# A change to a kernel

A Trainium2 kernel in raw Bass. Each change is traced through the code before it is run; then its result is given, and at the end why.

## The inputs

From the reference program:

~~~python
D_MODEL = 1024
BATCH = 1
SEQ = 512
DEPTH = 2
HEAD_DIM = 64
N_EVEN = (DEPTH + 1) // 2
N_ODD = DEPTH // 2
NORM_EPS = 1e-6
D_FF = ((8 * D_MODEL // 3 + 255) // 256) * 256
POOL_WINDOWS = (2, 4, 8, 16)
POOL_GROUPS = len(POOL_WINDOWS)
POOL_WIDTH = D_MODEL // 4
POOL_GC = POOL_WIDTH // POOL_GROUPS
ATTN_Q_HEADS = (3 * D_MODEL // 4) // HEAD_DIM
ATTN_KV_HEADS = ATTN_Q_HEADS // 3
GQA_GROUP = ATTN_Q_HEADS // ATTN_KV_HEADS
WINDOW = 128
ATTN_BLOCK = 128
ROPE_THETA = 10000.0
EVEN_IN = POOL_WIDTH + (ATTN_Q_HEADS + 2 * ATTN_KV_HEADS) * HEAD_DIM
EVEN_MIX = POOL_WIDTH + ATTN_Q_HEADS * HEAD_DIM
CONV_CH = D_MODEL // 2
CONV_K = 31
SSM_INNER = D_MODEL
SSM_HEAD_DIM = 64
SSM_HEADS = SSM_INNER // SSM_HEAD_DIM
SSM_GROUPS = 4
SSM_STATE = 128
SSM_CONV = 4
SSM_CHUNK = 128
SSM_XBC = SSM_INNER + 2 * SSM_GROUPS * SSM_STATE
ODD_IN = 2 * CONV_CH + SSM_INNER + SSM_XBC + 2 * SSM_HEADS
ODD_MIX = CONV_CH + SSM_INNER
GRID_W = 64
Q_BLOCK = 128
EPS = 1e-6
def setup_inputs(seed=0):
    out = dict(first_inputs(seed))
    for name, value in second_inputs(seed + 1).items():
        if name != "x":
            out[name + "_2"] = value
    return out
def setup_inputs(seed=0):
    import zlib
    import numpy as np
    out = dict(_drawn_inputs(seed))
    spreads = {}
    factors = {'ev_sink': 8.0,
     'cv_ln_b': 4.383,
     'ssm_conv_b': 2.782,
     'q_norm_g_2': 7.412,
     'k_norm_g_2': 7.501,
     'q_a_norm_g_2': 5.779}
    for name, (base, spread) in spreads.items():
        noise = np.random.default_rng([zlib.crc32(name.encode()), seed]).standard_normal(out[name].shape)
        drawn = base * np.exp(spread * noise) if base else spread * noise
        out[name] = jnp.asarray(drawn.astype(out[name].dtype))
    for name, factor in factors.items():
        out[name] = (out[name] * factor).astype(out[name].dtype)
    return out
~~~

## The kernel

This version passes the check below. Parts that the changes do not touch are left out, as marked.

~~~python
from contextlib import ExitStack
import concourse.bass as bass
import numpy as np
from concourse import mybir
P = 128
S = 512
D = 1024
KD = D // P
F = 2816
NF = F // P
EPS = 1e-6
RING = 4
AHEAD = 3
OPEN = 3
DOWN = (8, 8, 6)
ACCS = 4
STAT, SPREAD = 4, 5
SCORES, TURNED, HEADS = 4, 6, 7
F2 = 4096
NH = F2 // 2 // P
HD = 64
NEG = -1e30
POOL_W, Q_HEADS, KV_HEADS = 256, 12, 4
EVEN_PAIRS = [(0, 3), (1, 4), (2, 5), (6, 9), (7, 10), (8, 11)]
EVEN_ORDER = [("lin", 0), ("lin", 1), ("lin", 2), ("lin", 3), ("grp", 0), ("grp", 1), ("rot", 2)]
# ... lines 26 to 30 left out
SH, SG, SN = 16, 4, 128
ODD_LINS = 2 * CONV_T + 16 + 1 + 8
LOG_TERMS = 7
QR, KR = 3, 2
RAWS = 5
QK = 96
# ... lines 37 to 40 left out
class Counts:
    def __init__(self):
        self.blocks = 0
        self.tiles = 0
        self.hidden = 0
        self.sums = 0
        self.squares = 0
        self.norms = 0
        self.xr = 0
        self.xn = 0
        self.units = 0
        self.heads = 0
        self.marks = {}
    def at(self, name):
        return self.marks.get(name, 0)
    def copy(self):
        k = Counts()
        k.blocks, k.tiles, k.hidden, k.sums, k.squares = self.blocks, self.tiles, self.hidden, self.sums, self.squares
        k.norms, k.xr, k.xn, k.units, k.heads = self.norms, self.xr, self.xn, self.units, self.heads
        k.marks = dict(self.marks)
        return k
    def add(self, name, n):
        self.marks[name] = self.at(name) + n
# ... lines 64 to 72 left out
def build(nc, t, stop=99):
    with ExitStack() as ctx:
# ... lines 75 to 84 left out
        xh = sb("xh", [P, KD, S], F32R)
        xl = sb("xl", [P, KD, S], F32R)
# ... lines 87 to 90 left out
        meancol = sb("meancol", [P, 6])
        gains = sb("gains", [P, 20, KD])
        stat = sb("stat", [P, 2, 48])
        red = sb("red", [P, 3, 8])
        sq = sb("sq", [P, 2, S])
        sqsum = sb("sqsum", [P, S])
# ... lines 97 to 103 left out
        e_tab, e_wg, e_small, e_nsink, e_pw, e_u, e_a, e_qk, e_v, m_hi, m_lo = over(
# ... lines 105 to 122 left out
        b_tab, b_small, c_hi, c_lo, b_qk, b_va, krot, _, b_q, b_k, b_vb = over(
# ... lines 124 to 132 left out
        bank = [ctx.enter_context(nc.psum_tensor(f"bank{i}", [P, S], F32)) for i in range(8)]
# ... lines 134 to 136 left out
        w_rounded, w_rest = sem("w_rounded"), sem("w_rest")
        blocks_done, acc_drained = sem("blocks_done"), sem("acc_drained")
        silu_done, hh_done, hl_done = sem("silu_done"), sem("hh_done"), sem("hl_done")
        y_squared, sum_used = sem("y_squared"), sem("sum_used")
# ... lines 141 to 150 left out
        pooled, pool_rounded, pool_split = sem("pooled"), sem("pool_rounded"), sem("pool_split")
        scores_ready, rowmax_ready, probs_ready = sem("scores_ready"), sem("rowmax_ready"), sem("probs_ready")
        probs_scaled, probs_turned, turned_copied = sem("probs_scaled"), sem("probs_turned"), sem("turned_copied")
        attended, head_rounded, head_split = sem("attended"), sem("head_rounded"), sem("head_split")
# ... lines 155 to 167 left out
        def rest_done(g):
            return RING + g + 1
# ... lines 170 to 193 left out
        def products(pe, out, slot, hi, lo, first, last):
            for k in range(len(hi)):
                wh, wl = w_hi[:, slot, k * P:(k + 1) * P], w_lo[:, slot, k * P:(k + 1) * P]
                pe.matmul(out, wh, hi[k], start=first and k == 0, stop=False)
                pe.matmul(out, wh, lo[k], start=False, stop=False)
                mm = pe.matmul(out, wl, hi[k], start=False, stop=last and k == len(hi) - 1)
            mm.then_inc(blocks_done, 1)
        def sum_squares(pe, src, first, mean=0, to=STAT):
            for n in range(4):
                mm = pe.matmul(bank[to][:, n:n + 1], src[:, n * P:(n + 1) * P], meancol[:, mean:mean + 1],
                               start=first and n == 0, stop=True, skip_group_check=True)
            mm.then_inc(squares_summed, 1)
        def spread(pe, c, to=SPREAD):
            pe.wait_ge(rstd_ready, c.norms + 1)
            for n in range(4):
                mm = pe.matmul(bank[to][:, n * P:(n + 1) * P], stat[:, 1, n:n + 1].to_broadcast([P, P]),
                               ident[:], start=True, stop=True)
            mm.then_inc(spread_ready, 1)
        def std(act, c, n, source=STAT):
            act.wait_ge(squares_summed, c.squares + n)
            act.activation(stat[:, 0, 0:4], bank[source][:, 0:4], ACT.Sqrt, bias=EPS).then_inc(std_ready, 1)
        def rstd(dve, c):
            dve.wait_ge(std_ready, c.at("std") + 1)
            dve.reciprocal(stat[:, 1, 0:4], stat[:, 0, 0:4]).then_inc(rstd_ready, 1)
            dve.wait_ge(spread_ready, c.norms + 1)
# ... lines 219 to 233 stand in the diff
            def scaled(k):
                if k >= 2:
# ... lines 236 to 289 left out
        def part(pe, out, slot, k, hi, lo, first, last):
            wh, wl = w_hi[:, slot, k * P:(k + 1) * P], w_lo[:, slot, k * P:(k + 1) * P]
            pe.matmul(out, wh, hi, start=first, stop=False)
            pe.matmul(out, wh, lo, start=False, stop=False)
            return pe.matmul(out, wl, hi, start=False, stop=last)
        def pre_pe(pe, c):
            B, T = c.blocks, c.tiles
            for j in range(OPEN):
                pe.wait_ge(acc_drained, acc_free(T + j))
            pe.wait_ge(w_rest, rest_done(B + OPEN - 1))
            for k in range(KD):
                pe.wait_ge(xl_ready, c.xn + k + 1)
                for j in range(OPEN):
                    mm = part(pe, bank[(T + j) % ACCS][:], (B + j) % RING, k, xh[:, k, :], xl[:, k, :], k == 0, k == KD - 1)
                    if k == KD - 1:
                        mm.then_inc(blocks_done, 1)
            pe.wait_ge(squares_added, c.at("added") + KD - 1)
# ... lines 307 to 315 stand in the diff
            c.add("sq", KD)
            c.add("added", KD - 1)
            c.squares += 1
            c.xn += KD
        def norm_pe(pe, c):
            pe.wait_ge(squares_added, c.at("added") + KD - 1)
            sum_squares(pe, sqsum, True)
            spread(pe, c)
        def norm_act(act, c, src, ready):
# ... lines 325 to 327 left out
            std(act, c, 1)
            for k in range(KD):
                act.wait_ge(xn_ready, c.at("xnr") + k + 1)
                act.activation(xh[:, k, :], tmp[:, k % 2, :], ACT.Copy).then_inc(xh_ready, 1)
        def norm_dve(dve, c, src, gain):
# ... lines 333 to 340 left out
            for k in range(KD):
# ... lines 342 to 344 left out
                dve.tensor_tensor(xl[:, k, :], tmp[:, k % 2, :], xh[:, k, :].bitcast(F32), ALU.subtract)\
                   .then_inc(xl_ready, 1)
            dve.wait_ge(xl_ready, c.xn + KD)
        def norm_end(c):
# ... lines 349 to 364 stand in the diff
                for j in range(4):
                    load(sp, it * 4 + (B + j), (B + j) % RING, t["ffn_up"][i, it * 4 + j])
            B += 2 * NF
            with sp.Fori(0, 2) as it:
                for m in range(4):
                    for b, nk in enumerate(DOWN):
                        j = 3 * m + b
                        load(sp, it * 12 + (B + j), (B + j) % RING,
                             t["ffn_down"][i, it * 4 + m][:, b * 1024:b * 1024 + nk * P])
        def ffn_pool(pool, c, i):
            B = c.blocks
            with pool.Fori(1, NF // 2) as it:
                for j in range(4):
                    rest_block(pool, it * 4 + (B + j), (B + j) % RING, 1024)
            B += 2 * NF
# ... lines 380 to 382 left out
        def ffn_pe(pe, c, i):
            B, T = c.blocks, c.tiles
            with pe.Fori(1, NF // 2) as it:
                for j in range(4):
                    pe.wait_ge(acc_drained, it * 4 + acc_free(T + j))
                    pe.wait_ge(w_rest, it * 4 + rest_done(B + j))
                    products(pe, bank[(T + j) % ACCS][:], (B + j) % RING,
# ... lines 390 to 402 stand in the diff
        def ffn_act(act, c, i):
            B, T, H = c.blocks, c.tiles, c.hidden
# ... lines 405 to 415 left out
            with act.Fori(1, NF // 2) as it:
                two(it, False)
            c.tiles += 2 * NF
# ... lines 419 to 423 left out
        def ffn_dve(dve, ch, c, i):
            B, T, H = c.blocks, c.tiles, c.hidden
            with dve.Fori(0, NF // 2) as it:
                for n in range(2):
                    dve.wait_ge(blocks_done, it * 4 + block_done(B + 2 * n))
                    dve.wait_ge(hl_done, it * 2 + (H + n + 1))
                    dve.tensor_tensor(sig[:, n, :], bank[(T + 2 * n) % ACCS][:], factor, ALU.mult)\
                       .then_inc(acc_drained, 1)
                    dve.wait_ge(blocks_done, it * 4 + block_done(B + 2 * n + 1))
                    dve.tensor_tensor(h[:, n, :], bank[(T + 2 * n + 1) % ACCS][:], factor, ALU.mult)\
# ... lines 434 to 438 left out
                    dve.tensor_tensor(hl[:, it * 2 + n, :], h[:, n, :], hh[:, it * 2 + n, :].bitcast(F32),
                                      ALU.subtract).then_inc(hl_done, 1)
            c.tiles += 2 * NF
            y_begin(dve, ch)
            for m in range(KD):
                y_dve(dve, c, m, B + 2 * NF + 3 * m + 2)
                y_sum(dve, c, m)
            c.tiles -= 2 * NF
        def ffn_end(c):
            c.blocks += 2 * NF + 3 * KD
# ... lines 449 to 455 stand in the diff
                    for j in range(RING):
                        load(sp, it * RING + (g + j), (g + j) % RING, arr[it * RING + j])
# ... lines 458 to 466 left out
        def xs_of(hi, lo, n, first=0):
            return [hi[:, first + k, :] for k in range(n)], [lo[:, first + k, :] for k in range(n)]
        def take_block(pe, c):
            g = c.blocks
            pe.wait_ge(w_rest, rest_done(g))
            c.blocks += 1
            return g % RING
        def project(pe, c, tile, parts):
            pe.wait_ge(acc_drained, acc_free(tile))
            for b, (hi, lo) in enumerate(parts):
                products(pe, bank[tile % ACCS][:], take_block(pe, c), hi, lo, b == 0, b == len(parts) - 1)
        def project_values(pe, c, tile):
            pe.wait_ge(acc_drained, acc_free(tile))
            slot = take_block(pe, c)
            for n in range(4):
                out, tok = bank[tile % ACCS][:, n * P:(n + 1) * P], slice(n * P, (n + 1) * P)
                for k in range(KD):
# ... lines 484 to 486 left out
                    mm = pe.matmul(out, xl[:, k, tok], wh, start=False, stop=k == KD - 1)
            mm.then_inc(blocks_done, 1)
# ... lines 489 to 491 left out
        def y_begin(dve, ch):
            ch.link(dve.memset(sqsum[:], 0.0))
        def out_pe(pe, c, parts):
            for m in range(KD):
                project(pe, c, c.tiles + m, parts)
# ... lines 497 to 502 left out
        def out_dve(dve, ch, c, nblk, g0, y):
            y_begin(dve, ch)
            for m in range(KD):
                dve.wait_ge(blocks_done, block_done(g0 + nblk * m + nblk - 1))
                dve.tensor_copy(y[:, m, :], bank[(c.tiles + m) % ACCS][:]).then_inc(acc_drained, 1)
# ... lines 508 to 517 stand in the diff
                        pe.wait_ge(probs_ready, g - 1)
                    pe.matmul(bank[SCORES + g % 2][:, 0:u["keys"]], u["q"], u["k"], start=True, stop=True)\
                      .then_inc(scores_ready, 1)
                if 0 <= s - 2 < n:
                    u, g = units[s - 2], c.units + s - 2
                    pe.wait_ge(probs_scaled, g + 1)
                    if g:
                        pe.wait_ge(turned_copied, g)
                    for j in range(len(u["v"])):
                        mm = pe.transpose(bank[TURNED][:, j * P:(j + 1) * P], pbuf[:, g % 3, j * P:(j + 1) * P],
                                          ident[:])
                    mm.then_inc(probs_turned, 1)
                if 0 <= s - 3 < n:
                    u, g = units[s - 3], c.units + s - 3
                    pe.wait_ge(turned_copied, g + 1)
                    hd = c.heads + (s - 3) // 4
                    if (s - 3) % 4 == 0 and hd >= 2:
                        pe.wait_ge(head_split, hd - 1)
                    for j, v in enumerate(u["v"]):
# ... lines 537 to 546 stand in the diff
                    dve.wait_ge(scores_ready, g + 1)
                    if g >= 3:
                        dve.wait_ge(probs_turned, g - 2)
# ... lines 550 to 560 stand in the diff
                    dve.wait_ge(probs_ready, g + 1)
                    if u["mask"] is not None:
                        ch.link(dve.tensor_tensor(r[:, 4:5], r[:, 2:3], r[:, 3:4], ALU.add))
                        ch.link(dve.reciprocal(r[:, 5:6], r[:, 4:5]))
                    else:
# ... lines 566 to 577 stand in the diff
                    u, g = units[s], c.units + s
                    r = red[:, g % 3, :]
# ... lines 580 to 590 stand in the diff
                    if g >= 2:
                        act.wait_ge(attended, g - 1)
                    act.activation(ptb[:, g % 2, 0:u["keys"]], bank[TURNED][:, 0:u["keys"]], ACT.Copy)\
                       .then_inc(turned_copied, 1)
                if s - 4 >= 0 and (s - 4) % 4 == 3 and s - 4 < n:
                    u, g = units[s - 4], c.units + s - 4
                    act.wait_ge(attended, g + 1)
                    act.activation(u["hi"], bank[HEADS][u["half"], :], ACT.Copy).then_inc(head_rounded, 1)
        def attend_end(c, units):
            c.units += len(units)
            c.heads += len(units) // 4
        NB = S // P
        def even_units():
            units = []
            for j, pair in enumerate(EVEN_PAIRS):
                for side, head in enumerate(pair):
                    half = slice(side * HD, (side + 1) * HD)
                    keys = head // 3 // 2
                    for n in range(NB):
                        lo, hi = max(n - 1, 0), min(n + 1, NB - 1)
                        width = (hi - lo + 1) * P
# ... lines 612 to 618 stand in the diff
            return units
        def even_sp(sp, c):
            stream_sp(sp, c.blocks, t["ev_in"], 12)
# ... lines 622 to 625 left out
        def even_end(c):
            c.blocks += 20
            c.tiles += len(EVEN_ORDER)
# ... lines 629 to 631 left out
            attend_end(c, even_units())
            out_end(c)
        def even_pe(pe, c):
            k = Counts()
            k.blocks = c.blocks + OPEN + 1
            for n, (kind, i) in list(enumerate(EVEN_ORDER))[OPEN + 1:]:
                tile = c.tiles + n
                out = bank[tile % ACCS][:]
                if kind == "lin":
                    project(pe, k, tile, [xs_of(xh, xl, KD)])
                elif kind == "val":
                    project_values(pe, k, tile)
                elif kind == "rot":
# ... lines 645 to 647 left out
                    pe.matmul(out, e_tab[:, 2432:2560], raw[:, i % 2, :], start=True, stop=True).then_inc(side_done, 1)
# ... lines 649 to 651 left out
                    pe.wait_ge(tables_loaded, 48)
                    pe.matmul(out, e_wg[:, i, :], e_pw[:, i, :], start=True, stop=True).then_inc(side_done, 1)
# ... lines 654 to 664 stand in the diff
            act.dma_start(e_wg[:], t["ev_wg"]).then_inc(tables_loaded, 16)
            act.dma_start(e_small[:], t["ev_small"]).then_inc(tables_loaded, 16)
            g = c.blocks
            for n, (kind, i) in enumerate(EVEN_ORDER):
# ... lines 669 to 672 left out
                if kind == "lin" and i >= 2:
                    act.wait_ge(blocks_done, block_done(g - 1))
                    act.activation(raw[:, i % 2, :], bank[(c.tiles + n) % ACCS][:], ACT.Copy).then_inc(raw_copied, 1)
# ... lines 676 to 682 stand in the diff
        def even_dve(dve, ch, c):
            dve.wait_ge(tables_loaded, 48)
            ch.link(dve.memset(e_u[:], 0.0))
            ch.link(dve.tensor_scalar(e_nsink[:], e_small[:, 2:14], -1.0, None, ALU.mult))
            for q in range(2):
                ch.link(dve.tensor_tensor(e_tab[:, q * S:(q + 1) * S], e_tab[:, q * S:(q + 1) * S], factor, ALU.mult))
            side = c.at("side")
            for n, (kind, i) in enumerate(EVEN_ORDER):
                src = bank[(c.tiles + n) % ACCS][:]
                if kind == "lin" and i < 2:
                    dve.wait_ge(blocks_done, block_done(c.blocks + i))
# ... lines 694 to 698 left out
                    rows = slice(HD, P) if i == 0 else slice(0, P)
# ... lines 700 to 706 left out
                elif kind == "lin":
                    dve.wait_ge(raw_copied, c.at("raw") + i - 1)
                    dve.tensor_tensor(e_qk[:, i - 2, :], src, e_tab[:, 0:S], ALU.mult).then_inc(acc_drained, 1)
                elif kind == "rot":
# ... lines 711 to 714 left out
                    dve.tensor_tensor(tmp[:, i % 2, :], src, e_tab[:, S:2 * S], ALU.mult).then_inc(acc_drained, 1)
# ... lines 716 to 718 left out
                elif kind == "grp":
# ... lines 720 to 723 left out
                    dve.tensor_tensor(m_lo[:, i, :], tmp[:, i, :], m_hi[:, i, :].bitcast(F32), ALU.subtract)\
                       .then_inc(pool_split, 1)
                    dve.wait_ge(pool_split, i + 1)
                else:
                    dve.wait_ge(blocks_done, block_done(c.blocks + 10 + i))
# ... lines 729 to 735 stand in the diff
        SIGN, BACK, MASK_F, MASK_B = 0, 1, 2, 2 + P
        CW, CB_, LG, LB, SW, SB, DS, NG, DTB, ALOG = 0, 124, 128, 132, 136, 200, 216, 224, 232, 233
        LAST = 2 * CONV_T + 25
        PRODUCTS_AT = 0
        LN_AT = 48
        def odd_sp(sp, c):
            stream_sp(sp, c.blocks, t["od_in"], ODD_LINS)
            g = c.blocks + ODD_LINS
            for m in range(KD):
                for b, nk in enumerate((8, 4)):
                    n = 2 * m + b
                    load(sp, g + n, (g + n) % RING, t["od_out"][m][:, b * 1024:b * 1024 + nk * P])
# ... lines 748 to 795 left out
        def odd_pe(pe, c):
# ... lines 797 to 803 left out
            for n in range(4):
                tok = slice(n * P, (n + 1) * P)
                pe.transpose(bank[T % ACCS][:, n * 32:(n + 1) * 32], work[0:32, 2, tok], ident[0:32, 0:32])
                mm = pe.transpose(bank[T % ACCS][:, P + n * 32:P + (n + 1) * 32], o_r[:, tok], ident[0:32, 0:32])
            mm.then_inc(side_done, 1)
            def turn(j):
                pe.wait_ge(acc_drained, acc_free(T + 1 + j))
                pe.wait_ge(xbc_done, 16)
                n, half = j // 2, j % 2
                for q in range(4):
                    mm = pe.transpose(bank[(T + 1 + j) % ACCS][:, q * P:(q + 1) * P],
# ... lines 815 to 821 left out
            for s in range(n + 2):
# ... lines 823 to 844 left out
                if s < n:
                    head, st = units[s]
                    if s >= 2:
                        pe.wait_ge(exps_ready, s - 1)
                    for d, (lo, hi, mask) in enumerate(((st * P, S, o_mask[:, 0, :]), (0, (st + 1) * P, o_mask[:, 1, :]))):
# ... lines 850 to 853 left out
                        mm = pe.matmul(out[:, st * P:(st + 1) * P], identb[:], mask, start=False, stop=True,
                                       skip_group_check=True)
                    mm.then_inc(decays_spread, 1)
                if 0 <= s - 2 < n:
                    head, st = units[s - 2]
                    half, pair = slice(head % 2 * HD, (head % 2 + 1) * HD), head // 2
# ... lines 860 to 872 left out
            B, T = c.blocks + ODD_LINS, T + 9
# ... lines 874 to 881 left out
            for k8 in range(KD):
                pe.wait_ge(xl_ready, c.xn + k8 + 1)
                for m in range(2):
                    b, at = divmod(CONV_T + k8, 8)
                    mm = part(pe, bank[(T + m) % ACCS][:], (B + 2 * m + b) % RING, at, xh[:, k8, :], xl[:, k8, :],
# ... lines 887 to 893 left out
        def odd_act(act, c):
# ... lines 895 to 899 left out
            B, T = c.blocks, c.tiles
# ... lines 901 to 954 left out
            for i in range(CONV_T):
# ... lines 956 to 958 left out
                act.activation(tmp[:, i % 2, :], o_cv[:, i, :], ACT.Silu, bias=o_small[:, LB + i:LB + i + 1],
                               scale=o_small[:, LG + i:LG + i + 1]).then_inc(g_silu, 1)
# ... lines 961 to 968 left out
        def odd_dve(dve, ch, c):
            B, T = c.blocks, c.tiles
# ... lines 971 to 1069 left out
            def scale_in(j):
                n, half = j // 2, j % 2
# ... lines 1072 to 1083 left out
            for s in range(n + 3):
# ... lines 1085 to 1106 left out
                if s < n:
                    head, st = units[s]
# ... lines 1109 to 1130 left out
            k.add("std", 1)
# ... lines 1132 to 1137 left out
        SIDES2 = ([("spread", i) for i in range(RAWS)] + [("spread", RAWS), ("spread", RAWS + 1), ("rotkr", 0)]
# ... lines 1139 to 1142 left out
        UPS2 += [("kn", 0), ("rotup", 7), ("kn", 1), ("kn", 2), ("kn", 3)] + [("vb", i) for i in range(4)]
        ORDER2 = LINS2 + SIDES2 + UPS2
        UP_HEADS = (3, 3, 2)
# ... lines 1146 to 1156 stand in the diff
        def mix2_sp(sp, c, i):
            g = c.blocks
            stream_sp(sp, g, t["b_in"][i], len(LINS2))
            g += len(LINS2)
            for b, n in enumerate(UP_HEADS):
                w = QR * QK
# ... lines 1163 to 1167 left out
        def mix2_pool(pool, c):
# ... lines 1169 to 1171 left out
            for b, n in enumerate(UP_HEADS):
                rest_block(pool, g + b, (g + b) % RING, n * QR * QK)
# ... lines 1174 to 1195 left out
        def mix2_pe(pe, c):
# ... lines 1197 to 1199 left out
            def sums(i):
                pe.wait_ge(x_squared, c.at("sq") + i + 1)
                col = stat_cols(norm_group(i))
                for n in range(4):
                    src = sq[:, i % 2, n * P:(n + 1) * P]
                    if i < RAWS:
                        mm = pe.matmul(bank[STAT][:, col.start + 2 * n:col.start + 2 * n + 2], src, meancol[:, 4:6],
                                       start=i == 0 and n == 0, stop=True, skip_group_check=True)
                    else:
                        m = 2 if i < RAWS + QR else 3
                        mm = pe.matmul(bank[STAT][:, col.start + n:col.start + n + 1], src, meancol[:, m:m + 1],
                                       start=False, stop=True, skip_group_check=True)
                mm.then_inc(squares_summed, 1)
            for n, (kind, i) in enumerate(ORDER2):
# ... lines 1214 to 1220 left out
                elif kind == "spread":
# ... lines 1222 to 1224 left out
                    for m in range(4):
                        many = 2 if i < RAWS else 1
                        for half in range(many):
                            r = stat[:, 1, col + many * m + half:col + many * m + half + 1].to_broadcast([P, P // many])
                            rows = slice(half * HD, (half + 1) * HD) if many == 2 else slice(0, P)
                            mm = pe.matmul(out[rows, m * P:(m + 1) * P], r, ident[:], start=True, stop=True)
# ... lines 1231 to 1247 left out
                elif kind == "up":
# ... lines 1249 to 1253 left out
                    for q in range(QR):
# ... lines 1255 to 1258 left out
                        mm = pe.matmul(out[0:QK, :], wl, c_hi[:, q, :], start=False, stop=q == QR - 1)
                    mm.then_inc(blocks_done if i % 3 == 2 or i == 7 else up_done, 1)
                elif kind == "kn":
# ... lines 1262 to 1264 left out
                    for q in range(KR):
# ... lines 1266 to 1269 left out
                        mm = pe.matmul(out, wl, c_hi[:, QR + q, :], start=False, stop=q == KR - 1)
                    mm.then_inc(blocks_done if i == 3 else up_done, 1)
                else:
# ... lines 1273 to 1275 left out
                    for m in range(4):
                        tok = slice(m * P, (m + 1) * P)
                        for q in range(KR):
# ... lines 1279 to 1282 left out
                            mm = pe.matmul(out[:, tok], c_lo[:, QR + q, tok], wh, start=False, stop=q == KR - 1)
                    mm.then_inc(blocks_done if i == 3 else up_done, 1)
                if 1 <= n <= len(NORMS2):
                    sums(n - 1)
# ... lines 1287 to 1304 stand in the diff
                    out = bank[k.tiles % ACCS][:]
                    for j in range(4):
# ... lines 1307 to 1310 left out
                        mm = pe.matmul(out, wl, hi[:, j, :], start=False, stop=j == 3)
                    if q:
                        mm.then_inc(blocks_done, 1)
                    k.tiles += 1
            pe.wait_ge(merged_split, KD * (c.at("tables") + 1))
            out_pe(pe, k, [xs_of(mm_hi, mm_lo, KD)])
        def mix2_act(act, c, layer):
            act.wait_ge(blocks_done, block_done(c.blocks - 1))
# ... lines 1319 to 1323 left out
            for n, (kind, i) in enumerate(ORDER2):
# ... lines 1325 to 1335 left out
                elif kind == "kr":
                    act.wait_ge(blocks_done, block_done(g - 1))
                    act.activation(raw[0:QK, 0, :], src[0:QK, :], ACT.Copy).then_inc(raw_copied, 1)
                elif kind == "va":
                    act.wait_ge(squares_summed, c.squares + len(NORMS2))
                    act.activation(stat[:, 0, :], bank[STAT][:, 0:48], ACT.Sqrt, bias=EPS).then_inc(std_ready, 1)
                elif kind == "spread" and i >= RAWS:
# ... lines 1343 to 1349 left out
                elif kind == "up":
                    act.wait_ge(blocks_done if i % 3 == 2 or i == 7 else up_done, block_done(g - 1) if i % 3 == 2 or i == 7
                                else ups(c, i))
                    act.activation(raw[0:QK, (1 + i) % 2, :], src[0:QK, :], ACT.Copy).then_inc(raw_copied, 1)
                elif kind == "rotkr":
                    act.wait_ge(rotated, c.at("rotated") + 1)
# ... lines 1356 to 1364 stand in the diff
                for q in range(2):
                    round_ahead(act, g)
                    g += 1
                    act.wait_ge(acc_drained, drained(T + 4 * m + q))
                    act.activation(work[:, q, :], work[:, q, :], ACT.Sigmoid,
                                   bias=b_small[:, 8 + KD * q + m:9 + KD * q + m]).then_inc(gate_ready, 1)
# ... lines 1371 to 1378 left out
        def mix2_dve(dve, ch, c):
            T, B, L = c.tiles, c.blocks, c.at("tables")
# ... lines 1381 to 1383 left out
            for n, (kind, i) in enumerate(ORDER2):
# ... lines 1385 to 1435 left out
                elif kind == "up":
                    dve.wait_ge(raw_copied, c.at("raw") + 1 + i + 1)
                    dve.tensor_tensor(b_q[0:QK, i, :], src[0:QK, :], b_tab[0:QK, COS_B:COS_B + S], ALU.mult).then_inc(acc_drained, 1)
                elif kind == "rotup":
# ... lines 1440 to 1442 left out
                    dve.tensor_tensor(work[0:QK, 0, :], src[0:QK, :], b_tab[0:QK, SIN_B:SIN_B + S], ALU.mult).then_inc(acc_drained, 1)
                    dve.wait_ge(acc_drained, drained(T + n))
                    dve.tensor_tensor(b_q[0:QK, i, :], b_q[0:QK, i, :], work[0:QK, 0, :], ALU.add).then_inc(rotated, 1)
                elif kind == "kn":
                    if i == 3:
                        dve.wait_ge(blocks_done, block_done(B + len(LINS2) + 3))
                    else:
                        dve.wait_ge(up_done, 11 * L + 5 + i + 1)
                    ch.link(dve.tensor_copy(b_k[0:HD, 2 * i, :], src[0:HD, :]))
                    dve.tensor_copy(b_k[0:HD, 2 * i + 1, :], src[HD:P, :]).then_inc(acc_drained, 1)
                elif kind == "vb":
                    if i == 3:
                        dve.wait_ge(blocks_done, block_done(B + len(LINS2) + 4))
                    else:
# ... lines 1457 to 1465 stand in the diff
                for q in range(2):
                    dve.wait_ge(blocks_done, block_done(g + 3 * m + q))
                    dve.tensor_tensor(work[:, q, :], bank[(T + 4 * m + q) % ACCS][:], factor, ALU.mult).then_inc(acc_drained, 1)
                dve.wait_ge(gate_ready, 2 * (G + m) + 2)
                dve.wait_ge(blocks_done, block_done(g + 3 * m + 2))
                if G + m:
                    dve.wait_ge(merged_split, G + m)
                dve.tensor_tensor(work[:, 2, :], work[:, 0, :], bank[(T + 4 * m + 2) % ACCS][:], ALU.mult).then_inc(acc_drained, 1)
                dve.tensor_tensor(work[:, 3, :], work[:, 1, :], bank[(T + 4 * m + 3) % ACCS][:], ALU.mult).then_inc(acc_drained, 1)
# ... lines 1475 to 1480 left out
            out_dve(dve, ch, k, 1, g + 3 * KD, y)
        def ffn2_end(c):
# ... lines 1483 to 1489 stand in the diff
                stream_sp(sp, g, t["b_ffn_up"][i, part], NH)
                stream_sp(sp, g + NH, t["b_ffn_down"][i, part], 2 * KD)
                g += NH + 2 * KD
        def ffn2_pool(pool, c):
            stream_pool(pool, c.blocks + RING, 2 * (NH + 2 * KD) - RING)
        def ffn2_pe(pe, c):
            B, T = c.blocks, c.tiles
            for part in range(2):
                with pe.Fori(1 - part, NH // 4) as it:
                    for j in range(4):
                        pe.wait_ge(acc_drained, it * 4 + acc_free(T + j))
                        pe.wait_ge(w_rest, it * 4 + rest_done(B + j))
# ... lines 1502 to 1513 stand in the diff
                T += KD
        def ffn2_act(act, c):
            B, T, H = c.blocks, c.tiles, c.hidden
# ... lines 1517 to 1520 left out
            def square_relu(it, j):
                act.wait_ge(acc_drained, it * 4 + drained(T + j))
                act.wait_ge(hl_done, it * 4 + (H + j + 1))
                act.activation(h[:, j % 2, :], sig[:, j % 2, :], ACT.Square)
                act.activation(hh2[:, it * 4 + j, :], sig[:, j % 2, :], ACT.Square).then_inc(hh_done, 1)
            for part in range(2):
                if part == 0:
# ... lines 1528 to 1530 left out
                with act.Fori(1 - part, NH // 4) as it:
                    for j in range(4):
                        four(it, j)
                B += NH
                T += NH
                H += NH
                k = c.copy()
                k.tiles = T
                for m in range(KD):
# ... lines 1540 to 1545 stand in the diff
                B += 2 * KD
                T += KD
        def ffn2_dve(dve, ch, c):
            B, T, H = c.blocks, c.tiles, c.hidden
            for part in range(2):
                with dve.Fori(0, NH // 4) as it:
                    for j in range(4):
                        dve.wait_ge(blocks_done, it * 4 + block_done(B + j))
                        dve.scalar_tensor_tensor(out=sig[:, j % 2, :], in0=bank[(T + j) % ACCS][:], scalar=0.0,
                                                 in1=factor, op0=ALU.max, op1=ALU.mult).then_inc(acc_drained, 1)
                        dve.wait_ge(hh_done, it * 4 + (H + j + 1))
                        dve.tensor_tensor(hl2[:, it * 4 + j, :], h[:, j % 2, :], hh2[:, it * 4 + j, :].bitcast(F32),
                                          ALU.subtract).then_inc(hl_done, 1)
                B += NH
                T += NH
                H += NH
                if part:
                    y_begin(dve, ch)
                for m in range(KD):
                    dve.wait_ge(blocks_done, block_done(B + 2 * m + 1))
# ... lines 1566 to 1713 left out
def even_table():
# ... lines 1715 to 1718 left out
    mask = np.concatenate([np.where(j >= q, 0, NEG), np.zeros((P, P)), np.where(j <= q, 0, NEG)], 1)
# ... lines 1720 to 1723 left out
def rotation(n, width, first=0):
# ... lines 1725 to 1733 left out
        half = dim // 2
# ... lines 1735 to 1747 left out
    gate, up, down = a["ffn_w_gate"], a["ffn_w_up"], a["ffn_w_down"]
# ... lines 1749 to 1763 left out
        half = slice(g % 2 * HD, g % 2 * HD + HD)
# ... lines 1765 to 1824 left out
~~~

## The check

Each version is built for the chip and then run in the instruction-level simulator with its race detector on. The run must end, and the outputs must be finite and agree with the reference within bounds. A version can fail by a data race, a semaphore race, a deadlock, NaN or inf, wrong values, a read of memory that it has not written, or a refusal by the build. The simulator fills memory that was never written with NaN and refuses most reads of bytes that still belong to an earlier tile. The race detector takes semaphore waits and drains, with what follows from them, as order. Queue order serves between TensorE's matmuls and transposes, except in the row-tile case below; on another engine it does not order a compute instruction's write after an earlier compute instruction's read, whatever the distance. It also counts as data races, when nothing orders them, two engines on one PSUM bank and 32-partition quadrant, reads included; two matmuls from different row tiles of one tiling mode into one bank and quadrant; and two Pool instructions in which different Q7 cores both read or both write the same 16 partitions, the cores being counted from each operand's start partition. A wait on an engine's compute instruction covers its earlier compute instructions. Most reads of SBUF or PSUM bytes last written under another tensor's name are refused, padding included.

## Change 1, to the kernel above

~~~diff
--- before.py
+++ after.py
@@ -219,15 +219,17 @@
         def post_pe(pe, c):
             pe.wait_ge(sum_used, 2 + c.sums)
             sum_squares(pe, sqsum, True)
+            pe.wait_ge(y_squared, c.at("ysq"))
+            sum_squares(pe, sq[:, 1, :], False)
             spread(pe, c)
         def post_act(act, c):
-            std(act, c, 1)
+            std(act, c, 2)
         def post_dve(dve, c):
             rstd(dve, c)
         def post_end(c):
             c.norms += 1
             c.add("std", 1)
-            c.squares += 1
+            c.squares += 2
             c.xr += KD
         def grow_dve(dve, ch, c, gain, y, low):
             at = {}
@@ -307,9 +309,11 @@
             sum_squares(pe, sqsum, True)
             pe.wait_ge(acc_drained, acc_free(T + OPEN))
             pe.wait_ge(w_rest, rest_done(B + OPEN))
-            products(pe, bank[(T + OPEN) % ACCS][:], (B + OPEN) % RING,
-                     [xh[:, k, :] for k in range(KD)], [xl[:, k, :] for k in range(KD)], True, True)
-            spread(pe, c)
+            for k in range(KD):
+                if k == KD // 2:
+                    spread(pe, c)
+                mm = part(pe, bank[(T + OPEN) % ACCS][:], (B + OPEN) % RING, k, xh[:, k, :], xl[:, k, :], k == 0, k == KD - 1)
+            mm.then_inc(blocks_done, 1)
         def pre_end(c):
             c.norms += 1
             c.add("std", 1)
@@ -349,16 +353,21 @@
             pre_end(c)
             c.add("xnr", KD)
         def y_act(act, c, m, y):
+            act.wait_ge(sum_used, c.sums + m + 1)
+            if m == KD - 1:
+                load_sqrt(act)
             act.wait_ge(acc_drained, drained(c.tiles + m))
-            act.wait_ge(sum_used, c.sums + m + 1)
             act.activation(sq[:, m % 2, :], y[:, m, :], ACT.Square).then_inc(y_squared, 1)
+        def load_sqrt(act):
+            act.activation(red[:, 0, 7:8], meancol[:, 0:1], ACT.Sqrt)
         def y_dve(dve, c, m, blk):
             dve.wait_ge(blocks_done, block_done(blk))
             dve.tensor_copy(y[:, m, :], bank[(c.tiles + m) % ACCS][:]).then_inc(acc_drained, 1)
         def y_sum(dve, c, m):
-            dve.wait_ge(y_squared, c.sums + m + 1)
-            dve.wait_ge(sum_used, 2 + c.sums + m)
-            dve.tensor_tensor(sqsum[:], sqsum[:], sq[:, m % 2, :], ALU.add).then_inc(sum_used, 1)
+            if m < KD - 1:
+                dve.wait_ge(y_squared, c.at("ysq") + m + 1)
+                dve.wait_ge(sum_used, 2 + c.sums + m)
+                dve.tensor_tensor(sqsum[:], sqsum[:], sq[:, m % 2, :], ALU.add).then_inc(sum_used, 1)
         def ffn_sp(sp, c, i):
             B = c.blocks
             with sp.Fori(0, NF // 2) as it:
@@ -390,13 +399,13 @@
                              [xh[:, k, :] for k in range(KD)], [xl[:, k, :] for k in range(KD)], True, True)
             B += 2 * NF
             T += 2 * NF
-            pe.wait_ge(hl_done, 2 + c.hidden + NF)
             with pe.Fori(0, 2) as it:
                 for m in range(4):
                     pe.wait_ge(acc_drained, it * 4 + acc_free(T + m))
                     for b, nk in enumerate(DOWN):
                         j = 3 * m + b
                         pe.wait_ge(w_rest, it * 12 + rest_done(B + j))
+                        pe.wait_ge(hl_done, 2 + c.hidden + 8 * b + nk)
                         products(pe, bank[(T + m) % ACCS][:], (B + j) % RING,
                                  [hh[:, 8 * b + k, :] for k in range(nk)], [hl[:, 8 * b + k, :] for k in range(nk)],
                                  b == 0, b == 2)
@@ -449,7 +458,8 @@
             c.tiles += 2 * NF + KD
             c.hidden += NF
             c.add("h", NF)
-            c.sums += KD
+            c.sums += KD - 1
+            c.add("ysq", KD)
         def stream_sp(sp, g, arr, n):
             if n >= RING:
                 with sp.Fori(0, n // RING) as it:
@@ -508,10 +518,13 @@
                 y_sum(dve, c, m)
         def out_end(c):
             c.tiles += KD
-            c.sums += KD
-        def attend_pe(pe, c, units):
+            c.sums += KD - 1
+            c.add("ysq", KD)
+        def attend_pe(pe, c, units, fill):
             n = len(units)
             for s in range(n + 3):
+                if s in fill:
+                    fill[s]()
                 if s < n:
                     u, g = units[s], c.units + s
                     if g >= 2:
@@ -537,10 +550,10 @@
                         mm = pe.matmul(bank[HEADS][u["half"], u["n"] * P:(u["n"] + 1) * P], v,
                                        ptb[:, g % 2, j * P:(j + 1) * P], start=j == 0, stop=j == len(u["v"]) - 1)
                     mm.then_inc(attended, 1)
-        def attend_dve(dve, ch, c, units, scale):
+        def attend_dve(dve, ch, c, units):
             n = len(units)
             at = {}
-            for s in range(n + 5):
+            for s in range(n + 6):
                 if s < n:
                     u, g = units[s], c.units + s
                     r = red[:, g % 3, :]
@@ -550,11 +563,11 @@
                     if u["mask"] is not None:
                         ch.link(dve.tensor_tensor_reduce(pbuf[:, g % 3, 0:u["keys"]], bank[SCORES + g % 2][:, 0:u["keys"]],
                                                          u["mask"], 1.0, NEG, ALU.add, ALU.max, r[:, 0:1]))
-                        dve.tensor_scalar(r[:, 1:2], r[:, 0:1], -scale, u["nsink"], ALU.mult, ALU.min)\
+                        dve.tensor_scalar(r[:, 1:2], r[:, 0:1], -u["scale"], u["nsink"], ALU.mult, ALU.min)\
                            .then_inc(rowmax_ready, 1)
                     else:
                         ch.link(dve.reduce_max(r[:, 0:1], bank[SCORES + g % 2][:, 0:u["keys"]], mybir.AxisListType.X))
-                        dve.tensor_scalar(r[:, 1:2], r[:, 0:1], -scale, None, ALU.mult).then_inc(rowmax_ready, 1)
+                        dve.tensor_scalar(r[:, 1:2], r[:, 0:1], -u["scale"], None, ALU.mult).then_inc(rowmax_ready, 1)
                 if 0 <= s - 1 < n:
                     u, g = units[s - 1], c.units + s - 1
                     r = red[:, g % 3, :]
@@ -566,12 +579,12 @@
                         ch.link(dve.reciprocal(r[:, 5:6], r[:, 2:3]))
                     dve.tensor_scalar(pbuf[:, g % 3, 0:u["keys"]], pbuf[:, g % 3, 0:u["keys"]], r[:, 5:6], None,
                                       ALU.mult).then_inc(probs_scaled, 1)
-                if s - 4 >= 0 and (s - 4) % 4 == 3 and s - 4 < n:
-                    u, hd = units[s - 4], (s - 4) // 4
+                if s - 5 >= 0 and (s - 5) % 4 == 3 and s - 5 < n:
+                    u, hd = units[s - 5], (s - 5) // 4
                     dve.wait_ge(head_rounded, c.heads + hd + 1)
                     dve.tensor_tensor(u["lo"], bank[HEADS][u["half"], :], u["hi"].bitcast(F32), ALU.subtract)\
                        .then_inc(head_split, 1)
-        def attend_act(act, c, units, scale):
+        def attend_act(act, c, units):
             n = len(units)
             for s in range(n + 5):
                 if s < n:
@@ -580,11 +593,11 @@
                     act.wait_ge(rowmax_ready, g + 1)
                     if u["mask"] is not None:
                         act.activation(pbuf[:, g % 3, 0:u["keys"]], pbuf[:, g % 3, 0:u["keys"]], ACT.Exp,
-                                       bias=r[:, 1:2], scale=scale, accum_out=r[:, 2:3])
+                                       bias=r[:, 1:2], scale=u["scale"], accum_out=r[:, 2:3])
                         act.activation(r[:, 3:4], u["sink"], ACT.Exp, bias=r[:, 1:2]).then_inc(probs_ready, 1)
                     else:
                         act.activation(pbuf[:, g % 3, 0:u["keys"]], bank[SCORES + g % 2][:, 0:u["keys"]], ACT.Exp,
-                                       bias=r[:, 1:2], scale=scale, accum_out=r[:, 2:3]).then_inc(probs_ready, 1)
+                                       bias=r[:, 1:2], scale=u["scale"], accum_out=r[:, 2:3]).then_inc(probs_ready, 1)
                 if 0 <= s - 2 < n:
                     u, g = units[s - 2], c.units + s - 2
                     act.wait_ge(probs_turned, g + 1)
@@ -612,7 +625,7 @@
                         off = 0 if n else P
                         units.append(dict(
                             q=e_qk[half, 2 + j, n * P:(n + 1) * P], k=e_qk[half, keys, lo * P:(hi + 1) * P],
-                            keys=width, mask=e_tab[:, 1024 + off:1024 + off + width], n=n, half=half,
+                            keys=width, scale=HD ** -0.5, mask=e_tab[:, 1024 + off:1024 + off + width], n=n, half=half,
                             sink=e_small[:, 2 + head:3 + head], nsink=e_nsink[:, head:head + 1],
                             v=[e_v[:, keys, m * P + half.start:m * P + half.stop] for m in range(lo, hi + 1)],
                             hi=m_hi[half, 2 + j, :], lo=m_lo[half, 2 + j, :]))
@@ -654,11 +667,26 @@
             pe.wait_ge(acc_drained, drained(c.tiles + len(EVEN_ORDER) - 1))
             pe.wait_ge(rotated, 8)
             units = even_units()
-            attend_pe(pe, c, units)
-            pe.wait_ge(head_split, c.heads + 12)
-            pe.wait_ge(pool_split, 2)
-            k.tiles = c.tiles + len(EVEN_ORDER)
-            out_pe(pe, k, [xs_of(m_hi, m_lo, KD)])
+            B, T = c.blocks + 12, c.tiles + len(EVEN_ORDER)
+            def columns_of(ks):
+                for q in ks:
+                    for m in range(OPEN):
+                        mm = part(pe, bank[(T + m) % ACCS][:], (B + m) % RING, q, m_hi[:, q, :], m_lo[:, q, :],
+                                  q == 0, q == KD - 1)
+                        if q == KD - 1:
+                            mm.then_inc(blocks_done, 1)
+            def pooled_part():
+                pe.wait_ge(pool_split, 2)
+                pe.wait_ge(w_rest, rest_done(B + OPEN - 1))
+                columns_of((0,))
+            attend_pe(pe, c, units, {len(units) + 1: pooled_part, len(units) + 2: lambda: columns_of((1,))})
+            pe.wait_ge(head_split, c.heads + len(units) // 4 - 2)
+            columns_of(range(2, KD - 1))
+            pe.wait_ge(head_split, c.heads + len(units) // 4)
+            columns_of((KD - 1,))
+            k.blocks = B + OPEN
+            for m in range(OPEN, KD):
+                project(pe, k, T + m, [xs_of(m_hi, m_lo, KD)])
         def even_act(act, c):
             act.wait_ge(blocks_done, block_done(c.blocks - 1))
             act.dma_start(e_tab[:], t["tab_even"]).then_inc(tables_loaded, 16)
@@ -676,7 +704,7 @@
                 if kind == "grp":
                     act.wait_ge(acc_drained, drained(c.tiles + n))
                     act.activation(m_hi[:, i, :], tmp[:, i, :], ACT.Copy).then_inc(pool_rounded, 1)
-            attend_act(act, c, even_units(), HD ** -0.5)
+            attend_act(act, c, even_units())
             k = Counts()
             k.tiles, k.sums = c.tiles + len(EVEN_ORDER), c.sums
             out_act(act, k, 1, c.blocks + 12, y)
@@ -729,7 +757,7 @@
                     scale_values(dve, e_v[:, i, :], src)
             dve.wait_ge(acc_drained, drained(c.tiles + len(EVEN_ORDER) - 1))
             dve.wait_ge(rotated, 8)
-            attend_dve(dve, ch, c, even_units(), HD ** -0.5)
+            attend_dve(dve, ch, c, even_units())
             k = Counts()
             k.tiles, k.sums = c.tiles + len(EVEN_ORDER), c.sums
             out_dve(dve, ch, k, 1, c.blocks + 12, y)
@@ -1146,11 +1174,11 @@
         def mix2_blocks():
             return [1024] * len(LINS2) + [n * QR * QK for n in UP_HEADS] + [1024, 1024] + [1024] * (3 * KD) + [1024] * KD
         def grouped_units():
-            return [dict(q=b_qk[half, j, n * P:(n + 1) * P], k=b_qk[half, 4, :], keys=S, mask=None, n=n, half=half,
+            return [dict(q=b_qk[half, j, n * P:(n + 1) * P], k=b_qk[half, 4, :], keys=S, scale=HD ** -0.5, mask=None, n=n, half=half,
                          v=[b_va[:, m * P + half.start:m * P + half.stop] for m in range(4)], hi=ya_hi[half, j, :], lo=ya_lo[half, j, :])
                     for j in range(4) for half in (slice(0, HD), slice(HD, P)) for n in range(4)]
         def latent_units():
-            return [dict(q=b_q[0:QK, head, n * P:(n + 1) * P], k=b_k[0:QK, head, :], keys=S, mask=None, n=n, half=half,
+            return [dict(q=b_q[0:QK, head, n * P:(n + 1) * P], k=b_k[0:QK, head, :], keys=S, scale=QK ** -0.5, mask=None, n=n, half=half,
                          v=[b_vb[:, head // 2, m * P + half.start:m * P + half.stop] for m in range(4)], hi=yb_hi[half, head // 2, :],
                          lo=yb_lo[half, head // 2, :])
                     for head in range(8) for half in (slice(head % 2 * HD, head % 2 * HD + HD),) for n in range(4)]
@@ -1287,18 +1315,18 @@
             pe.wait_ge(acc_drained, drained(c.tiles + len(ORDER2) - 1))
             pe.wait_ge(rotated, c.at("rotated") + RAWS + 1 + 8)
             pe.wait_ge(kr_copied, c.at("tables") + 1)
-            units = grouped_units()
-            attend_pe(pe, k, units)
-            attend_end(k, units)
-            units = latent_units()
-            attend_pe(pe, k, units)
-            attend_end(k, units)
-            pe.wait_ge(head_split, k.heads)
             k.tiles = c.tiles + len(ORDER2)
+            units = grouped_units() + latent_units()
+            def gate():
+                project(pe, k, k.tiles, [xs_of(xh, xl, KD)])
+                k.tiles += 1
+            attend_pe(pe, k, units, {len(units) + 1: gate, len(units) + 2: gate})
             for m in range(KD):
-                for q in range(2):
-                    project(pe, k, k.tiles, [xs_of(xh, xl, KD)])
-                    k.tiles += 1
+                if m:
+                    gate()
+                    gate()
+                else:
+                    pe.wait_ge(head_split, c.heads + len(units) // 4)
                 slot = take_block(pe, k)
                 for q, (hi, lo) in enumerate(((ya_hi, ya_lo), (yb_hi, yb_lo))):
                     pe.wait_ge(acc_drained, acc_free(k.tiles))
@@ -1356,9 +1384,7 @@
                     act.activation(b_k[HD:QK, :, :], krot[HD:QK, :].unsqueeze(1).broadcast_to([QK - HD, 8, S]), ACT.Copy)\
                        .then_inc(kr_copied, 1)
             k = c.copy()
-            for units, scale in ((grouped_units(), HD ** -0.5), (latent_units(), QK ** -0.5)):
-                attend_act(act, k, units, scale)
-                attend_end(k, units)
+            attend_act(act, k, grouped_units() + latent_units())
             T += len(ORDER2)
             G = KD * c.at("tables")
             for m in range(KD):
@@ -1457,9 +1483,7 @@
                         dve.wait_ge(up_done, 11 * L + 8 + i + 1)
                     dve.tensor_copy(b_vb[:, i, :], src[:]).then_inc(acc_drained, 1)
             k = c.copy()
-            for units, scale in ((grouped_units(), HD ** -0.5), (latent_units(), QK ** -0.5)):
-                attend_dve(dve, ch, k, units, scale)
-                attend_end(k, units)
+            attend_dve(dve, ch, k, grouped_units() + latent_units())
             T += len(ORDER2)
             G, g = KD * L, B + len(LINS2) + 5
             for m in range(KD):
@@ -1483,7 +1507,8 @@
             c.blocks += 2 * (NH + 2 * KD)
             c.tiles += 2 * (NH + KD)
             c.hidden += 2 * NH
-            c.sums += KD
+            c.sums += KD - 1
+            c.add("ysq", KD)
         def ffn2_sp(sp, c, i):
             g = c.blocks
             for part in range(2):
@@ -1502,12 +1527,12 @@
                         products(pe, bank[(T + j) % ACCS][:], (B + j) % RING, *xs_of(xh, xl, KD), True, True)
                 B += NH
                 T += NH
-                pe.wait_ge(hl_done, 2 + c.hidden + NH * (part + 1))
                 with pe.Fori(0, 2) as it:
                     for m in range(4):
                         pe.wait_ge(acc_drained, it * 4 + acc_free(T + m))
                         for b in range(2):
                             pe.wait_ge(w_rest, it * 8 + rest_done(B + 2 * m + b))
+                            pe.wait_ge(hl_done, 2 + c.hidden + NH * part + 8 * (b + 1))
                             products(pe, bank[(T + m) % ACCS][:], (B + 2 * m + b) % RING,
                                      *xs_of(hh2, hl2, 8, 8 * b), b == 0, b == 1)
                 B += 2 * KD
@@ -1540,6 +1565,8 @@
                     for b in range(2):
                         round_ahead(act, B + 2 * m + b)
                     if part:
+                        if m == KD - 1:
+                            load_sqrt(act)
                         act.wait_ge(acc_drained, drained(T + m))
                         act.wait_ge(sum_used, c.sums + m + 1)
                         act.activation(sq[:, m % 2, :], y_b[:, m, :], ACT.Square).then_inc(y_squared, 1)
~~~

### Trace

1. Hunks in order.
- `post_pe`/`post_act`/`post_end`: a second `sum_squares` from `sq[:, 1, :]` into bank 4; two `squares_summed` increments.
- `pre_pe`: block `B + OPEN` is run by `part`, with `spread` (bank 5) before column 4.
- `y_act`/`load_sqrt`/`y_sum`: waits swapped, a dummy Sqrt into `red[:, 0, 7:8]`, the eighth sum dropped, new mark `ysq`.
- `ffn_pe`, `ffn2_pe`: `hl_done` waits per block.
- `ffn_end`, `out_end`, end of ffn2: `sums += KD - 1`, `ysq += KD`.
- `attend_*`: `fill`, scale per unit, head split one step later.
- `even_pe`: three output tiles opened early in banks 0–3.
- `mix2_*`: the two attentions joined, two gate projections as fills.

2. Post norm. Do the partial sums reach bank 4 whole? The first call has `start=first and n == 0`, so column 0 clears the bank's bits in all four quadrants and columns 1–3 find clear bits and overwrite. The second call passes False throughout, and the Trainium skill's PSUM page says such a matmul adds where the bit is set. All four columns add. The source is m=7, 7 % 2 = 1, hence `sq[:, 1, :]`. `std(act, c, 2)` waits for both increments, so ScalarE does not read bank 4 between them, and `c.squares += 2` matches.

3. Counts. `sum_used` stands at 2 + sums before a run. `y_sum` m=0..6 leaves it at 2 + sums + 7, and `sums += 7` makes `2 + c.sums` in `post_pe` exact. `y_squared` gets eight increments, matching `ysq += KD`. `y_act` m=2 waits sums+3, reached by `y_sum(0)`, the last reader of `sq[0]`; m=7 waits sums+8, reached by `y_sum(5)`, the last reader of `sq[1]`. For m=0 the wait sums+1 is already met in the next run. Does that leave `sq[0]` open against the old `y_sum(6)`? `post_pe` waits for that sum, then raises `squares_summed`, on which `std` on ScalarE waits before any later `y_act`. The PE read of `sq[1]` precedes the same increment.

4. Which Counts reaches `y_sum`? `even_dve` uses `k = Counts()` with only tiles and sums set, so `k.at("ysq")` is 0. That would be a stale wait if an earlier run had squared. With `DEPTH = 2`, `N_EVEN` is 1 and the even mixer is layer 0, so nothing precedes it and 0 is right. `mix2_dve` uses `c.copy()`, which copies the marks. In `odd_dve` the assignment of `k` is left out; `k.add("std", 1)` is seen, and nothing printed makes it an empty count. The callers of `out_end` in odd and mix2 are also left out.

5. `load_sqrt`. Who wrote `meancol` before ScalarE reads it? The writer is left out, but PE already read it in the pre norm's `sum_squares`, and ScalarE's `std` waited on that. Column 7 of `red` is outside every printed use (`r[:, 0:6]`). Two dummy writes in successive runs: the first is covered by `y_squared` of m=7, PE waits on that, and ScalarE waits on `squares_summed` before the next. Swapping the two waits makes no cycle, because `y_sum(m-2)` needs only earlier squares.

6. `pre_pe`. Before the loop all `xl_ready` waits and `sum_squares` have issued. At k=4 `spread` waits `rstd_ready`, which needs `std_ready`, which needs `squares_summed`, already issued. The open group lies in a bank of 0–3, the spread in bank 5, so neither clears the other's bits. `blocks_done` rises once, by the last `mm`. Could ScalarE or VectorE wait for this block before the rstd? The pre-norm lines for them are left out; nothing printed shows such a wait.

7. Down projections. ffn: b=0,1,2 give 8, 16, 22 above `2 + c.hidden`, and the columns read are 0–7, 8–15, 16–21. `hl_done` for column n also follows `hh_done`, since the subtraction reads `hh`. ffn2: 8 and 16 per part, NH=16, with `NH * part` added. An early start in bank (T+m) % 4 still waits `acc_free(T + m)`, so VectorE reading the last up tiles sits on other banks. VectorE's next up tiles need blocks that PE has already issued. That closes both loops.

8. Head split at s-5. For head hd ScalarE rounds at step 4hd+7 and VectorE splits at 4hd+8; the last unit, s-5 = n-1, falls at n+4, inside `range(n + 6)`. PE at step 4hd+3 waits for head hd-2, split at VectorE step 4hd. That step needs scores from PE step 4hd, issued before. No cycle. In bank 7 the heads alternate halves, so PE writing hd+1 is in other quadrants than the readers of hd, and hd+2 is gated by `head_split`.

9. Joined attentions. Grouped units end on the upper half and latent ones start at half 0, so alternation holds; g runs on from `c.units` + 32 with the same guards (`probs_ready` g-1, `probs_turned` g-2, `turned_copied` g, `attended` g-1). Row tiles change from 64 to 96 rows of `q`, but score banks alternate and PE waits `probs_ready` between two uses of one bank. Scale now sits in each unit: `HD` for grouped, `QK` for latent, and `HD` for even. The removed `attend_end(k)` calls leave `k.heads` old, and the new wait uses `c.heads + len(units) // 4` = c.heads + 16.

10. Even fills. n=48, so the fills run at s=49 and 50, inside `range(51)`. `columns_of` has no `acc_drained` wait of its own; the earlier `pe.wait_ge(acc_drained, drained(c.tiles + len(EVEN_ORDER) - 1))` frees all four banks. Column 0 starts with `start=True` in three different banks. Columns 0 and 1 follow `pool_split` 2. Then 10 heads cover pairs 0–4, columns 2–6, which is `range(2, 7)`; the last wait covers column 7. Three blocks B..B+2 occupy three of four slots; `rest_done(B + 2)` needs them rounded before ScalarE enters attention. `AHEAD = 3` and `round_ahead` suggest so, but its body is left out. Afterwards `k.blocks = B + OPEN`, and m=3..7 use `project` with its own waits; `blocks_done` rises in order m=0,1,2.

11. mix2 fills. `gate` at s=n+1 and n+2 takes blocks g and g+1, then m=0 takes g+2; m≥1 calls `gate` twice first. The order gate, gate, merge is the old one, so tile numbers `T + 4 * m + q` and blocks `g + 3 * m + q` still fit. `xh` and `xl` were read after attention before, so they are alive. Only two blocks are needed before attention ends, within the look-ahead of three.

12. Forecast. The riskiest new access is the PE read of `sq[:, 1, :]` into the half-summed bank 4; `pe.wait_ge(y_squared, c.at("ysq"))` and `std(act, c, 2)` close it. What remains is in lines left out: the pre-norm order on ScalarE, rounding ahead of attention, and odd's counts. No printed line leads to a failure, so a pass is expected; a deadlock over weight rounding would be the next candidate.

Verdict before the run: it passes the check (chance of passing: 82 in 100).

### Result

The version failed with a data race.

~~~text
RaceCondition: Single-core race (core 0)
WRITE(sq) without proper synchronization with prior op READ(sq) which is DVE instruction #503, but this WRITE is only synchronized with DVE instructions through #502.
Prior Instruction I-19811 : DVE TensorTensor wait:S[sum_used]>=9 out=[dt.float32@sqsum_set:[[512, 128], [1, 512]]] in=[dt.float32@sqsum_set:[[512, 128], [1, 512]], dt.float32@sq_set:[[1024, 128], [1, 512]]] op=AluOpType.add  update:S[sum_used]++1
Current Instruction I-15501 : ACT Activation wait:S[acc_drained]>=79 out=[dt.float32@sq_set:[[1024, 128], [1, 512]]] in=[dt.float32@y_set:[[4096, 128], [1, 512]], 0, 1, 0] func=ActivationFunctionType.Square  update:S[y_squared]++1
~~~

## Trying a fix

The DVE read waits `sum_used` for 9, so it is `y_sum` with `c.sums` 7 and m=0, in layer 0's ffn. The ACT `Square` waits `acc_drained` for 79. With 22 + 8 + 44 tiles before it and a likely preset of `ACCS`, that is m=0 of the same run. Its order through DVE #502 then ends at the tile's copy, and #503 is the sum that should follow this very Square. The sum ran first, so its `y_squared` wait was met by old squares. The change moved that count from `c.sums` to the mark `ysq`. The printed `out_end` would give 9, so a left-out line likely loses the mark; `even_dve`'s `Counts()` drops it visibly. The count must come from the field that the message shows intact: eight squares per seven sums. `post_pe` needs the same.

~~~diff
--- before.py
+++ after.py
@@ -220,5 +220,5 @@
             pe.wait_ge(sum_used, 2 + c.sums)
             sum_squares(pe, sqsum, True)
-            pe.wait_ge(y_squared, c.at("ysq"))
+            pe.wait_ge(y_squared, c.sums // (KD - 1) * KD)
             sum_squares(pe, sq[:, 1, :], False)
             spread(pe, c)
@@ -366,5 +366,5 @@
         def y_sum(dve, c, m):
             if m < KD - 1:
-                dve.wait_ge(y_squared, c.at("ysq") + m + 1)
+                dve.wait_ge(y_squared, c.sums // (KD - 1) * KD + m + 1)
                 dve.wait_ge(sum_used, 2 + c.sums + m)
                 dve.tensor_tensor(sqsum[:], sqsum[:], sq[:, m % 2, :], ALU.add).then_inc(sum_used, 1)
~~~

For `c.sums` 7 the wait becomes 8 + m + 1, so `y_sum` 0 needs the ninth square, whichever count object carries it. `even_dve` copies `sums`, and every printed end adds seven. No new semaphore or increment is added. The weak point is that the printed calls already seem to carry the mark into ffn; if it was intact there, the message returns unchanged. Left-out ends that add eight sums would also break the arithmetic. Chance of passing: 42 in 100.

The patched version passed the check.

The pass confirms that the base of the `y_squared` wait was the fault; the patched version was not run on a chip. The patch cures the fault, and the order it adds is the one that the sum needs. The run was not the ffn after the mixer but the even mixer's own, reached with 44 + 8 + 22 tiles. The message's counts fit both readings; what decides is that the printed ffn hands `c` itself to `y_sum`, where old and new base agree, while in `even_dve` they differ, 0 against 8. The order of the calls and the body of `drained` are left out. The left-out line was a guess: `k = Counts()` alone loses the mark. "`post_pe` needs the same" is false: its `c` keeps the mark, and that hunk is untested alone.

## Why change 1 failed

The deciding rule is in the code: `y_sum` takes its base from a mark that the count handed to it does not carry. In `even_dve`, `k.tiles, k.sums = c.tiles + len(EVEN_ORDER), c.sums` fills a fresh count and leaves `marks` empty, so `k.at("ysq")` is 0.

The message's 9 is `2 + c.sums` with seven sums, so one run came before the even mixer and raised `y_squared` by 8; the tile count fits an ffn. The mixer's seven waits are then 1 to 7, all long met, and none holds VectorE back until its square is written.

In the passing kernel `c.sums + m + 1` served here, and `k.sums` was carried over.

A chip would be harmed: the add may read `sq` before its square is written and sum whatever `sq` held before. The Trainium skill's overview says engines synchronize only through semaphores.

The trace in hindsight. Step 4 went wrong. It saw that `k = Counts()` makes `k.at("ysq")` 0 and named the stale wait, then dismissed it: "the even mixer is layer 0, so nothing precedes it and 0 is right". `N_EVEN` and `DEPTH` bound the mixers, not what runs before the first one.

The printed code speaks against that. `even_act` opens with `act.wait_ge(blocks_done, block_done(c.blocks - 1))`, a wait on a block before the even mixer's own, whose first block is `c.blocks`. The fresh count also takes over `c.sums` deliberately, so sums could be non-zero while the mark was dropped.

Step 3's match of eight increments to `ysq += KD` is true of `c`; it does not reach this `k`. Step 12's "No printed line leads to a failure" falls with step 4. The deadlock it named next did not occur, and the patched version passed the check.

To carry over. When a change moves a wait's base from one counter to a new mark, check every place that builds a fresh count object for that wait and see that it carries the mark. Do not take a stage as first from layer numbers when its own waits name earlier work.
